# A change to a kernel

A Trainium2 kernel in raw Bass. Each change is traced through the code before it is run; then its result is given, and at the end why.

## The inputs

From the reference program:

~~~python
D_MODEL = 1024
BATCH = 1
SEQ = 256
DEPTH = 4
DEC_BATCH = 8
DEC_SEQ = 1
PAST_LEN = 256
PAGE_SIZE = 128
N_MIXERS = 3
N_RET_LAYERS = (DEPTH + 2) // 3
N_POOL_LAYERS = (DEPTH + 1) // 3
N_ATT_LAYERS = DEPTH // 3
RET_HEADS = 4
RET_DK = D_MODEL // RET_HEADS
RET_DV = 2 * D_MODEL // RET_HEADS
RET_CHUNK = 128
RET_IN = 2 * RET_HEADS * RET_DK + 2 * RET_HEADS * RET_DV
POOL_WINDOWS = (2, 4, 8, 16)
POOL_GROUPS = len(POOL_WINDOWS)
POOL_GW = D_MODEL // POOL_GROUPS
POOL_PREV = max(POOL_WINDOWS) - 1
ATT_GROUPS = ((128, 1), (512, 4), (2048, 16))
ATT_HEADS = 16
ATT_DH = D_MODEL // ATT_HEADS
ATT_IN = len(ATT_GROUPS) * 3 * ATT_HEADS * ATT_DH
FFN_HIDDEN = ((8 * D_MODEL + 3 * 256 - 1) // (3 * 256)) * 256
NORM_EPS = 1e-6
GN_EPS = 1e-5
NEG_INF = -1e30
kernel_name = 'hybrid_retention_pool_dilated_decoder_step'
_drawn_inputs = setup_inputs
def setup_inputs(seed: int = 0) -> dict:
    key = jax.random.key(seed)
    ks = jax.random.split(key, 16)
    d = D_MODEL
    def nrm(k, shape, scale=1.0):
        return jax.random.normal(k, shape, jnp.float32) * scale
    wb = [min(w, PAST_LEN) for (w, _) in ATT_GROUPS]
    return {
        'x_prompt': nrm(ks[0], (BATCH, SEQ, d)),
        'x_sample': nrm(ks[1], (DEC_BATCH, DEC_SEQ, d)),
        'state_ret': nrm(ks[2], (N_RET_LAYERS, DEC_BATCH, RET_HEADS, RET_DK, RET_DV)),
        'state_pool': nrm(ks[3], (N_POOL_LAYERS, DEC_BATCH, POOL_PREV, d)),
        'cache_kv_g0': nrm(ks[4], (N_ATT_LAYERS, DEC_BATCH, wb[0], 2, ATT_HEADS, ATT_DH)),
        'cache_kv_g1': nrm(ks[5], (N_ATT_LAYERS, DEC_BATCH, wb[1], 2, ATT_HEADS, ATT_DH)),
        'cache_kv_g2': nrm(ks[6], (N_ATT_LAYERS, DEC_BATCH, wb[2], 2, ATT_HEADS, ATT_DH)),
        'norm_gains': 1.0 + nrm(ks[7], (DEPTH, 4, d), 0.05),
        'w_in_ret': nrm(ks[8], (N_RET_LAYERS, d, RET_IN), d ** -0.5),
        'w_out_ret': nrm(ks[9], (N_RET_LAYERS, RET_HEADS * RET_DV, d), (RET_HEADS * RET_DV) ** -0.5),
        'w_grp_pool': nrm(ks[10], (N_POOL_LAYERS, POOL_GROUPS, POOL_GW, POOL_GW), POOL_GW ** -0.5),
        'scale_pool': 1.0 + nrm(ks[11], (N_POOL_LAYERS, d), 0.1),
        'w_in_attn': nrm(ks[12], (N_ATT_LAYERS, d, ATT_IN), d ** -0.5),
        'w_out_attn': nrm(ks[13], (N_ATT_LAYERS, d, d), d ** -0.5),
        'w_ffn_in': nrm(ks[14], (DEPTH, d, 2 * FFN_HIDDEN), d ** -0.5),
        'w_ffn_out': nrm(ks[15], (DEPTH, FFN_HIDDEN, d), FFN_HIDDEN ** -0.5),
    }
def setup_inputs(seed=0):
    import zlib
    import numpy as np
    out = dict(_drawn_inputs(seed))
    spreads = {}
    factors = {}
    for name, (base, spread) in spreads.items():
        noise = np.random.default_rng([zlib.crc32(name.encode()), seed]).standard_normal(out[name].shape)
        drawn = base * np.exp(spread * noise) if base else spread * noise
        out[name] = __import__('jax').numpy.asarray(drawn.astype(out[name].dtype))
    for name, factor in factors.items():
        out[name] = (out[name] * factor).astype(out[name].dtype)
    return out
~~~

## The kernel

This version passes the check below. Parts that the changes do not touch are left out, as marked.

~~~python
from contextlib import ExitStack
import numpy as np
import concourse.bass as bass
from concourse import mybir
F32 = mybir.dt.float32
F32R = mybir.dt.float32r
ALU = mybir.AluOpType
ACT = mybir.ActivationFunctionType
AX = mybir.AxisListType
P = 128
D = 1024
SEQ = 256
DECB = 8
T = SEQ + DECB
KD = D // P
# ... lines 16 to 18 left out
RH, RDK, RDV = 4, 256, 512
AH, ADH = 16, 64
# ... lines 21 to 25 left out
UC = 256
UMAX = 8 * UC
RAW = 3
SPL = 3
# ... lines 30 to 35 left out
def shape_tables():
# ... lines 37 to 56 left out
    at = 0
# ... lines 58 to 81 left out
def trunk(nc, io):
# ... lines 83 to 90 left out
    for sub in range(N_SUB):
# ... lines 92 to 125 left out
    NU = len(units)
    size = [int(np.prod(u.shape[1:])) for u in units]
    on_pool = []
    for sub in range(N_SUB):
        end = where[sub + 1, "in"] if sub + 1 < N_SUB else NU
# ... lines 131 to 137 stand in the diff
    pair_at = {}
    npair = 0
    for sub in range(N_SUB):
        pair_at[sub, "in"] = npair
        if sub % 2:
# ... lines 143 to 147 left out
        pair_at[sub, "out"] = npair
        npair += 4
    ret_subs = [s for s in range(0, N_SUB, 2) if s // 2 % 3 == 0]
    POOL_SUB, ATT_SUB = 2, 4
# ... lines 152 to 155 left out
    def gn_cols(h, late=False):
        if h < RH - 1:
            return slice(0, T)
        return slice(SEQ, T) if late else slice(0, SEQ)
    def gbase(sub):
        return KD * sub
# ... lines 162 to 164 left out
    with ctx:
        def sb(name, shape, dt=F32, stack=ctx):
            return stack.enter_context(nc.sbuf_tensor(name, shape, dt))
        def sem(name):
            return ctx.enter_context(nc.semaphore(name))
        acc = ctx.enter_context(nc.psum_tensor("acc", [P, 4, 512], F32))
        mix = ctx.enter_context(nc.psum_tensor("mix", [P, 4, 512], F32))
        raw = sb("raw", [P, RAW, UMAX])
        w_hi = sb("w_hi", [P, SPL, UMAX], F32R)
        w_lo = sb("w_lo", [P, SPL, UMAX], F32R)
# ... lines 175 to 177 left out
        g_hi_all = sb("g_hi", [P, KD, T + DECB], F32R)
        g_lo_all = sb("g_lo", [P, KD, T + DECB], F32R)
        g_hi, g_lo = g_hi_all[:, :, 0:T], g_lo_all[:, :, 0:T]
# ... lines 181 to 255 left out
        dPT = sq[:, 7, 64:128].rearrange("p (x n) -> p x n", x=2)
        nmax, lsum, rl = rstd_post[:, 0:2], rstd_post[:, 2:4], rstd_post[:, 4:6]
        qstage = sq[:, 7, 132:180].rearrange("p (t r) -> p t r", t=2)
        sc = (sc0, sc1)
# ... lines 260 to 268 stand in the diff
        raw_landed = [sem(f"raw_landed{i}") for i in range(RAW)]
        hi_split, lo_by_dve, lo_by_pool = sem("hi_split"), sem("lo_by_dve"), sem("lo_by_pool")
        unit_done, half_done, acc_read = sem("unit_done"), sem("half_done"), sem("acc_read")
        init_turned, init_read = sem("init_turned"), sem("init_read")
# ... lines 273 to 307 left out
        sc_done, sc_biased, max_ready, p_exp, rl_ready, p_ready = (
            sem("sc_done"), sem("sc_biased"), sem("max_ready"), sem("p_exp"), sem("rl_ready"), sem("p_ready"))
# ... lines 310 to 312 left out
        qb_done, qb_read, ds_ready, ds_turned, dmax_ready, dp_exp, dp_ready, dpt_done, dpt_ready, dpv_done, \
            dpv_read = (sem("qb_done"), sem("qb_read"), sem("ds_ready"), sem("ds_turned"), sem("dmax_ready"),
                        sem("dp_exp"), sem("dp_ready"), sem("dpt_done"), sem("dpt_ready"), sem("dpv_done"),
# ... lines 316 to 320 left out
        def _(sp):
# ... lines 322 to 331 left out
            for u in range(NU):
# ... lines 333 to 339 left out
                if u >= RAW:
                    v = u - RAW
                    sp.wait_ge(lo_by_pool if on_pool[v] else lo_by_dve, lo_count[v])
# ... lines 343 to 354 left out
        def _(act):
            A = nc.scalar.activation
            def hi(u):
                if u >= NU:
                    return
                act.wait_ge(raw_landed[u % RAW], 16 * (u // RAW + 1))
                if u >= SPL:
                    act.wait_ge(unit_done, u - SPL + 1)
                A(w_hi[:, u % SPL, 0:size[u]], raw[:, u % RAW, 0:size[u]], ACT.Copy).then_inc(hi_split, 1)
# ... lines 364 to 385 left out
            def post_square(sub, p):
                pair = pair_at[sub, "out"] + p
                if p < 3:
                    act.wait_ge(acc_read, pair + 1)
# ... lines 390 to 392 left out
                else:
                    A(warm[:], eps_rms, ACT.Sqrt)
                    for t in range(2):
                        if t == 0:
                            act.wait_ge(half_done, sums_at(sub))
                        else:
                            act.wait_ge(unit_done, out_end(sub))
                        A(sq[:, 6 + t, :], acc[:, 2 * (pair % 2) + t, 0:T], ACT.Square).then_inc(y_squared, 1)
            def post_std(sub):
                act.wait_ge(stat, 2 * sub + 2)
                A(std[:], mix[:, 0, 0:T], ACT.Sqrt, bias=eps_rms, scale=1.0 / D).then_inc(std_ready, 1)
                act.wait_ge(acc_read, pair_at[sub, "out"] + 4)
# ... lines 405 to 410 left out
            def first_norm():
                for k in range(KD):
                    act.wait_ge(init_read, k + 1)
                    A(g_hi[:, k, :], xT[:, k, :], ACT.Copy, scale=gains[:, k, 0:1]).then_inc(g_hi_ready, 1)
# ... lines 415 to 422 left out
            def ret_mixer(sub):
# ... lines 424 to 481 left out
                for h in range(RH):
                    gh, par = RH * r + h, h % 2
# ... lines 484 to 543 left out
                uo = where[sub, "out"]
# ... lines 545 to 572 left out
            def ffn(sub):
                lay = sub // 2
                u0, uo = where[sub, "in"], where[sub, "out"]
                p0 = pair_at[sub, "in"]
                for j in range(KF // 2):
# ... lines 578 to 600 left out
                    act.wait_ge(acc_read, p0 + 2 * j + 1)
# ... lines 602 to 625 left out
            def att_mixer(sub):
                u0, p0, uo = where[sub, "in"], pair_at[sub, "in"], where[sub, "out"]
# ... lines 628 to 641 left out
                def row_out(n):
                    quad, g, kv = n // 6, n // 2 % 3, n % 2
                    par = quad % 2
                    act.wait_ge(row_turned, n + 1)
                    dst = avrow[:, par, g] if kv else akrow
                    if kv == 0 and krows[0]:
                        act.wait_ge(kv_stored, 16 * krows[0])
                    if quad >= 2 and n % 6 == 0:
                        act.wait_ge(row_stored[par], 16 * 3 * (quad // 2))
                    if quad and n % 6 == 0:
                        act.wait_ge(srow_stored[1 - par], 16 * 6 * ((quad + 1) // 2))
                        act.wait_ge(new_k_in, 16 * 3 * quad)
                        act.wait_ge(new_v_in, 16 * 3 * quad)
                    A(dst, mix[:, 2, :].rearrange("p (c k) -> p c k", c=2), ACT.Copy)
                    A(srow[:, g, kv, :], mix[0:DECB, 3, 0:UC], ACT.Copy).then_inc(row_evac, 1)
                    act.wait_ge(row_evac, n + 1)
                    cols = slice(quad * UC, (quad + 1) * UC)
                    out = kv_p[g][0, 0].rearrange("w t h e -> w t (h e)")[:, kv, cols]
                    if g == 0:
                        src = dst[:, 1, :]
                    else:
                        out, src = out.rearrange("(c p) n -> p c n", p=P), dst
                    act.dma_start(out, src).then_inc(row_stored[par] if kv else kv_stored, 16)
                    if kv == 0:
                        krows[0] += 1
                    sout = kv_s[g][0, :, 0].rearrange("b t h e -> b t (h e)")[:, kv, cols]
                    act.dma_start(sout, srow[:, g, kv, :]).then_inc(srow_stored[par], 16)
                def exps(i):
                    n = 3 * P * (i % 2 + 1)
                    act.wait_ge(max_ready, i + 1)
                    A(sc[i % 2][:, 0:n], sc[i % 2][:, 0:n], ACT.Exp, bias=nmax[:, i % 2:i % 2 + 1],
                      accum_out=lsum[:, i % 2:i % 2 + 1]).then_inc(p_exp, 1)
                def scaled(i):
                    n = 3 * P * (i % 2 + 1)
                    act.wait_ge(rl_ready, i + 1)
                    A(sc[i % 2][:, 0:n], sc[i % 2][:, 0:n], ACT.Copy, scale=rl[:, i % 2:i % 2 + 1])\
                        .then_inc(p_ready, 1)
                def turned_out(i):
                    n = 3 * P * (i % 2 + 1)
                    act.wait_ge(pt_done, i + 1)
                    A(pT[:, 0:n], mix[:, 0:2, :].rearrange("p b n -> p (b n)")[:, 0:n], ACT.Copy)\
                        .then_inc(pt_ready, 1)
                def decode(quad, s):
                    if s == 0:
                        act.wait_ge(qr_turned, quad + 1)
                        A(qs[0:3 * DECB, :], mix[0:3 * DECB, 2, 0:UC], ACT.Copy).then_inc(qs_hi, 1)
                    if s <= 3:
                        act.wait_ge(tab_att, 16)
                        if quad or s:
                            act.wait_ge(qb_done, 8 * quad + 2 * s)
                        at = 9 * P + 2 * AH + 16 * s
                        A(qsel[:].rearrange("p b (j r) -> p (b j) r", j=8),
                          tatt[:, at:at + 16].unsqueeze(2).broadcast_to([P, 16, 16]), ACT.Copy).then_inc(qsel_ready, 1)
                    if s == 5:
                        act.wait_ge(dmax_ready, quad + 1)
                        A(dP, mix[0:32, 2, 0:2 * P], ACT.Exp, bias=dst[:, 0:1], accum_out=dst[:, 1:2])\
                            .then_inc(dp_exp, 1)
                def new_rows(quad, kv):
                    act.wait_ge(row_evac, 6 * quad + 5 + kv)
                    if quad:
                        if kv:
                            act.wait_ge(dpv_read, 2 * quad)
                        else:
                            act.wait_ge(qb_read, 8 * quad)
                    for g in range(3):
                        act.dma_start((kc, vc)[kv][NEW_ROW[g]:NEW_ROW[g] + 1, :, 1, :], srow[:, g, kv, :])\
                            .then_inc((new_k_in, new_v_in)[kv], 16)
                def ao_hi(k):
                    A(g_hi[:, k, :], y[:, k, :], ACT.Copy).then_inc(ao_hi_ready, 1)
                for n in range(36):
                    quad, s = n // 9, n % 9
                    if n:
                        hi(u0 + n + 2)
                    if quad:
                        decode(quad - 1, s)
                    if round_at(n - 1) is not None:
                        scaled(round_at(n - 1))
                    if n and (n - 1) % 3:
                        row_out(2 * ((n - 1) // 3) + (n - 1) % 3 - 1)
                    if s == 8:
                        new_rows(quad, 0)
                    if quad and s == 0:
                        new_rows(quad - 1, 1)
                    if round_at(n - 1) is not None:
# ... lines 726 to 755 stand in the diff
                    act.wait_ge(srow_stored[par], 16 * 12)
                post_std(sub)
            for sub in range(N_SUB):
                if sub:
                    pre_norm(sub)
# ... lines 761 to 766 left out
                elif sub == ATT_SUB:
# ... lines 768 to 770 left out
            for half in range(2):
# ... lines 772 to 775 left out
                A(srows_out[:, cols], acc[0:DECB, half, :], ACT.Copy).then_inc(fin_by_act, 1)
        @block.vector
        def _(dve):
# ... lines 779 to 788 left out
            def lo(u):
                if u >= NU or on_pool[u]:
                    return
                dve.wait_ge(hi_split, u + 1)
                TT(w_lo[:, u % SPL, 0:size[u]], raw[:, u % RAW, 0:size[u]],
                   w_hi[:, u % SPL, 0:size[u]].bitcast(F32), ALU.subtract).then_inc(lo_by_dve, 1)
            def pair_bank(pair):
                return acc[:, 2 * (pair % 2):2 * (pair % 2) + 2, 0:T]
            def g_rest(sub, k):
# ... lines 798 to 801 left out
                STT(g_lo[:, k, :], xT[:, k, :],
                    gains[:, k, 4 * (sub // 2) + kind:4 * (sub // 2) + kind + 1],
                    g_hi[:, k, :].bitcast(F32), ALU.mult, ALU.subtract).then_inc(g_lo_ready, 1)
            def pre_sum(sub):
                if sub == POOL_SUB:
                    return
                dve.wait_ge(x_squared, 4 * sub + 2)
                link(TT(sq[:, 0:2, :], sq[:, 0:2, :], sq[:, 2:4, :], ALU.add))
            def pre_rest(sub):
# ... lines 811 to 816 stand in the diff
            def post_evac(sub, p, u):
                if p == 3:
                    dve.wait_ge(y_squared, 5 * sub + 3)
                    TT(sq[:, 0:2, :], sq[:, 0:2, :], sq[:, 4:6, :], ALU.add).then_inc(post_summed, 1)
                pair = pair_at[sub, "out"] + p
                if p < 3:
                    dve.wait_ge(unit_done, u + 1)
                if p == 3:
                    for t in range(2):
                        dve.wait_ge(y_squared, 5 * sub + 4 + t)
                        ins = nc.vector.tensor_copy(y[:, 6 + t, :], acc[:, 2 * (pair % 2) + t, 0:T])
                    ins.then_inc(acc_read, 1)
                else:
                    nc.vector.tensor_copy(y[:, 2 * p:2 * p + 2, :], pair_bank(pair)).then_inc(acc_read, 1)
# ... lines 831 to 833 left out
            def post_update(sub):
# ... lines 835 to 837 left out
                done = {}
                def scaled(a, b):
                    dve.wait_ge(y_gained, 4 * sub + a // 2 + 1)
                    done[a] = mark(TT(y[:, a:b, :], y[:, a:b, :], wide(rstd_post[:], b - a), ALU.mult))
                def added(a, b):
                    dve.wait_ge(dve_step, done[a])
# ... lines 844 to 872 left out
            dve.wait_ge(init_read, KD)
# ... lines 874 to 878 left out
            def ret_mixer(sub):
# ... lines 880 to 902 left out
                def gn_center(h, late=False):
                    cols = gn_cols(h, late)
                    o = oT[:, h % 2, :, cols]
                    dve.wait_ge(gn_mu, 5 * r + h + late + 1)
                    STT(o, wide(mix[:, h // 3, cols], 4), -1.0 / RDV, o, ALU.mult, ALU.add).then_inc(gn_cent, 1)
                def gn_inverse(h, late=False):
                    cols = gn_cols(h, late)
                    dve.wait_ge(gn_std, 5 * r + h + late + 1)
# ... lines 911 to 917 left out
                for h in range(RH):
                    gh, par = RH * r + h, h % 2
                    ub, pb = u0 + 6 * h, pair_at[sub, "in"] + 6 * h
                    def evac(s):
                        dst = (rq[:, par], rk[:], rv[:, 0], rv[:, 1], gT[:, par, 0:2, :], gT[:, par, 2:4, :])[s]
                        dve.wait_ge(unit_done, ub + s + 1)
                        TT(dst, pair_bank(pb + s), wide(rstd_pre[:], 2), ALU.mult).then_inc(acc_read, 1)
                    for s in range(4):
# ... lines 926 to 933 left out
                        if s == 1:
                            dve.wait_ge(acc_read, pb + 2)
# ... lines 936 to 1003 left out
            def ffn(sub):
                lay = sub // 2
                u0, uo, p0 = where[sub, "in"], where[sub, "out"], pair_at[sub, "in"]
                for j in range(KF // 2):
# ... lines 1008 to 1017 left out
                    dve.wait_ge(unit_done, u0 + 2 * j + 2)
                    if n:
                        dve.wait_ge(hid_ready, n)
                    TT(up[:], pair_bank(p0 + 2 * j + 1), wide(rstd_pre[:], 2), ALU.mult).then_inc(acc_read, 1)
                    dve.wait_ge(acc_read, p0 + 2 * j + 2)
# ... lines 1023 to 1030 left out
            def pool_mixer(sub):
                u0, p0 = where[sub, "in"], pair_at[sub, "out"]
                def evac(g):
                    w = WINDOWS[g]
                    banks = acc[:, 2 * ((p0 + g) % 2):2 * ((p0 + g) % 2) + 2, :]
                    dve.wait_ge(unit_done, u0 + g + 1)
                    if g >= 2:
                        dve.wait_ge(pooled, g - 1)
                        dve.wait_ge(acc_read, p0 + g - 1)
                    link(TT(pad[:, g % 2, :, 16:], banks[:, :, 0:T], wide(rstd_pre[:], 2), ALU.mult))
                    STT(y[:, 2 * g:2 * g + 2, SEQ:T], pad[:, g % 2, :, 16 + SEQ:], 1.0 / w - 1.0,
                        banks[:, :, T:T + DECB], ALU.mult, ALU.add).then_inc(acc_read, 1)
# ... lines 1043 to 1065 left out
                TT(tail[:], tail[:], gains[:, :, 4 * (sub // 2):4 * (sub // 2) + 1]
                   .broadcast_to([P, KD, PREV + DECB]), ALU.mult).then_inc(tail_ready, 1)
                for j in (3, 4, 5):
                    lo(u0 + j)
            def att_mixer(sub):
                u0, p0, uo = where[sub, "in"], pair_at[sub, "in"], where[sub, "out"]
                s_first = slopes()[0]
                def pv_evac(i):
                    quad, hh, c = i // 8, i % 8 // 2, i % 2
                    a = 64 * (hh % 2)
                    dve.wait_ge(pv_done, i + 1)
                    nc.vector.tensor_copy(y[a:a + 64, 2 * quad + hh // 2, c * P:(c + 1) * P],
                                          mix[a:a + 64, 1, 2 * P:3 * P]).then_inc(pv_read, 1)
                def biased(i):
                    quad, hh, c = i // 8, i % 8 // 2, i % 2
                    n = 3 * P * (c + 1)
                    if i == 0:
                        dve.wait_ge(tab_att, 16)
                    dve.wait_ge(sc_done, i + 1)
                    STT(sc[i % 2][:, 0:n], TB[c], -float(s_first[4 * quad + hh]), scores_in(i)[:, 0:n],
                        ALU.mult, ALU.add).then_inc(sc_biased, 1)
                    dve.wait_ge(sc_biased, i + 1)
                    nc.vector.tensor_reduce(nmax[:, i % 2:i % 2 + 1], sc[i % 2][:, 0:n], AX.X, ALU.max,
                                            negate=True).then_inc(max_ready, 1)
                def inverse(i):
                    dve.wait_ge(p_exp, i + 1)
                    nc.vector.reciprocal(rl[:, i % 2:i % 2 + 1], lsum[:, i % 2:i % 2 + 1]).then_inc(rl_ready, 1)
                def decode(q, s):
# ... lines 1094 to 1122 left out
                def decode_end(q, s):
                    if s == 5:
                        dve.wait_ge(dp_exp, q + 1)
                        link(nc.vector.reciprocal(dst[:, 2:3], dst[:, 1:2]))
                        TS(dP, dP, dst[:, 2:3], None, ALU.mult).then_inc(dp_ready, 1)
                    if s >= 7:
                        t = s - 7
                        dve.wait_ge(dpv_done, 2 * q + t + 1)
                        for half in range(2):
                            a = 64 * half
                            src = mix[a:a + 64, 3, 320 + 32 * t:352 + 32 * t].rearrange("p (b h) -> p b h", h=4)
                            ins = nc.vector.tensor_copy(y[a:a + 64, 2 * q + t, SEQ:T], src[:, :, 2 * t + half])
                        ins.then_inc(dpv_read, 1)
                def ao_lo(k):
                    dve.wait_ge(ao_hi_ready, k + 1)
                    TT(g_lo[:, k, :], y[:, k, :], g_hi[:, k, :].bitcast(F32), ALU.subtract).then_inc(ao_lo_ready, 1)
                for n in range(36):
                    quad, s = n // 9, n % 9
                    if quad:
                        decode(quad - 1, s)
                    if round_at(n - 1) is not None:
                        inverse(round_at(n - 1))
                    if n:
                        lo(u0 + n + 2)
                    if quad:
                        decode_end(quad - 1, s)
                    par, g, kind = quad % 2, s // 3, s % 3
                    dve.wait_ge(unit_done, u0 + n + 1)
                    if kind == 0:
                        STT(aq[:, par, g], pair_bank(p0 + n), ADH ** -0.5, wide(rstd_pre[:], 2),
                            ALU.mult, ALU.mult).then_inc(acc_read, 1)
                    else:
                        TT(ak[:, par, g] if kind == 1 else av, pair_bank(p0 + n),
                           wide(rstd_pre[:], 2), ALU.mult).then_inc(acc_read, 1)
                    if s == 7:
                        dve.wait_ge(acc_read, p0 + n)
                        if quad:
                            dve.wait_ge(qr_turned, quad)
                        nc.vector.tensor_copy(qstage.rearrange("p t (g b) -> p g t b", g=3),
                                              aq[:, par, :, :, SEQ:T]).then_inc(q_staged, 1)
                    if round_at(n - 2) is not None:
# ... lines 1164 to 1183 stand in the diff
                    lo(uo + p + 2)
                    post_evac(sub, p, uo + p)
            for sub in range(N_SUB):
                if sub % 2:
                    ffn(sub)
                elif sub == POOL_SUB:
                    pool_mixer(sub)
                elif sub == ATT_SUB:
# ... lines 1192 to 1200 left out
        def _(pool):
            TT = nc.gpsimd.tensor_tensor
            def lo(u):
                if u >= NU or not on_pool[u]:
                    return
                pool.wait_ge(hi_split, u + 1)
                TT(w_lo[:, u % SPL, 0:size[u]], raw[:, u % RAW, 0:size[u]],
                   w_hi[:, u % SPL, 0:size[u]].bitcast(F32), ALU.subtract).then_inc(lo_by_pool, 1)
            def ret_mixer(sub):
                r = ret_subs.index(sub)
                u0 = where[sub, "in"]
                if r:
                    pool.wait_ge(unit_done, u0)
# ... lines 1214 to 1243 left out
            for sub in range(N_SUB):
# ... lines 1245 to 1249 left out
                elif sub == ATT_SUB:
                    pool.wait_ge(lo_by_pool, lo_count[where[sub, "in"] + 1])
                    pool.wait_ge(unit_done, where[sub, "in"])
# ... lines 1253 to 1264 left out
        def _(pe):
            MM, TR = nc.tensor.matmul, nc.tensor.transpose
            def proj(u, pair, x_hi, x_lo, ks, first=True, last=True, ready=None, at=0,
                     done=True, between=()):
                between = dict(enumerate(between))
# ... lines 1270 to 1272 left out
                pe.wait_ge(hi_split, u + 1)
                if first and pair >= 2:
                    pe.wait_ge(acc_read, pair - 1)
# ... lines 1276 to 1278 left out
                for t, k in order:
# ... lines 1280 to 1282 left out
                    out, wh = acc[:, 2 * (pair % 2) + t, 0:T], w_hi[:, u % SPL, o:o + P]
# ... lines 1284 to 1286 left out
                pe.wait_ge(lo_by_pool if on_pool[u] else lo_by_dve, lo_count[u])
# ... lines 1288 to 1293 left out
                if done:
                    ins.then_inc(unit_done, 1)
            def proj_two(sub):
                u, pair = where[sub, "in"], pair_at[sub, "in"]
                pe.wait_ge(hi_split, u + 2)
                if pair:
                    pe.wait_ge(acc_read, pair)
                for k in range(KD):
# ... lines 1302 to 1304 left out
                    for i in range(2):
                        for t in range(2):
                            out, wh = acc[:, 2 * ((pair + i) % 2) + t, 0:T], w_hi[:, (u + i) % SPL, k * UC + t * P:
# ... lines 1308 to 1310 left out
                    for i in range(2):
                        if k == 0:
                            pe.wait_ge(lo_by_pool if on_pool[u + i] else lo_by_dve, lo_count[u + i])
# ... lines 1314 to 1317 left out
                        if k == KD - 1:
                            ins.then_inc(unit_done, 1)
            def proj_last(u, pair, x_hi, x_lo, ks, first):
                pe.wait_ge(hi_split, u + 1)
                pe.wait_ge(lo_by_pool if on_pool[u] else lo_by_dve, lo_count[u])
                if first:
                    pe.wait_ge(acc_read, pair - 1)
                for t in range(2):
                    out = acc[:, 2 * (pair % 2) + t, 0:T]
                    for k in range(len(ks)):
                        wh = w_hi[:, u % SPL, k * UC + t * P:k * UC + t * P + P]
                        MM(out, wh, x_hi[:, ks[k], :], start=first and k == 0, stop=False)
                        MM(out, wh, x_lo[:, ks[k], :], start=False, stop=False)
                    for k in range(len(ks)):
                        ins = MM(out, w_lo[:, u % SPL, k * UC + t * P:k * UC + t * P + P], x_hi[:, ks[k], :],
                                 start=False, stop=(k == len(ks) - 1))
                    ins.then_inc(unit_done if t else half_done, 1)
            def column_sums(parts, signal):
                for j, (src, wait) in enumerate(parts):
                    if wait:
                        pe.wait_ge(*wait)
                    ins = MM(mix[:, 0, 0:T], ones, src, start=(j == 0), stop=(j == len(parts) - 1))
# ... lines 1340 to 1343 left out
            def post_stat(sub):
                if sub == POOL_SUB:
                    column_sums([(sq[:, k, :], (y_squared, 5 * sub + (1, 1, 2, 2, 3, 3, 4, 5)[k])) for k in range(KD)],
                                stat)
                    pe.wait_ge(tail_ready, 1)
                    for k in range(KD):
                        ins = TR(mix[0:PREV + DECB, 2 + k // 4, (k % 4) * P:(k % 4 + 1) * P], tail[:, k, :], ident)
                    ins.then_inc(tail_turned, 1)
                    return
                column_sums([(sq[:, 0, :], (post_summed, sums_at(sub))), (sq[:, 1, :], None),
# ... lines 1354 to 1360 stand in the diff
                if k >= 4:
                    pe.wait_ge(init_read, k - 3)
                if k == 4:
                    pe.wait_ge(in_rest, 16)
# ... lines 1365 to 1369 left out
            def proj_first():
                for u in range(2):
                    pe.wait_ge(hi_split, u + 1)
                    for k in range(KD):
                        pe.wait_ge(g_lo_ready, k + 1)
                        for t in range(2):
                            out, wh = acc[:, 2 * u + t, 0:T], w_hi[:, u, k * UC + t * P:k * UC + t * P + P]
                            MM(out, wh, g_hi[:, k, :], start=(k == 0), stop=False)
                            MM(out, wh, g_lo[:, k, :], start=False, stop=False)
                pre_stat(0)
                for u in range(2):
                    pe.wait_ge(lo_by_pool if on_pool[u] else lo_by_dve, lo_count[u])
                    for t in range(2):
                        for k in range(KD):
                            ins = MM(acc[:, 2 * u + t, 0:T], w_lo[:, u, k * UC + t * P:k * UC + t * P + P],
                                     g_hi[:, k, :], start=False, stop=(k == KD - 1))
                    ins.then_inc(unit_done, 1)
            def ret_mixer(sub):
# ... lines 1388 to 1418 left out
                def gn_mean(h, late=False):
                    if h < 3 or late:
                        pe.wait_ge(os_ready, RH * r + h + 1)
                    pe.wait_ge(gn_sum, 5 * r + h + late + 1)
                    gn_sum_of(h, late, 2, gn_mu)
                def gn_variance(h, late=False):
                    pe.wait_ge(gn_sq, 5 * r + h + late + 1)
                    gn_sum_of(h, late, 4, gn_var)
                for h in range(RH):
                    gh, par = RH * r + h, h % 2
                    ub, pb = u0 + 6 * h, pair_at[sub, "in"] + 6 * h
                    for s in range(6):
# ... lines 1431 to 1444 left out
                        if s == 2:
                            pe.wait_ge(acc_read, pb + 2)
# ... lines 1447 to 1462 left out
                        if s == 4:
                            pe.wait_ge(acc_read, pb + 4)
# ... lines 1465 to 1502 left out
                uo, po = where[sub, "out"], pair_at[sub, "out"]
# ... lines 1504 to 1508 left out
                proj(uo, po, ro_hi, ro_lo, first_half, last=False,
                     between=(lambda: sample(24), lambda: second(25, gn_mean), lambda: sample(26)))
                sample(27)
                proj(uo + 1, po + 1, ro_hi, ro_lo, first_half, last=False,
                     between=(lambda: sample(28), lambda: second(29, gn_variance), lambda: sample(30)))
                sample(31)
                pe.wait_ge(ro_lo_ready, 5 * r + 3)
                proj(uo + 2, po, ro_hi, ro_lo, pieces[0], first=False, last=False, done=False,
                     between=(lambda: query(30), None, lambda: query(31)))
                proj(uo + 3, po + 1, ro_hi, ro_lo, pieces[0], first=False, last=False, done=False,
                     between=(lambda: gn_mean(3, True), None, lambda: gn_variance(3, True)))
# ... lines 1520 to 1522 left out
                for p in (2, 3):
                    for j in range(2):
                        if (p, j) == (3, 1):
                            proj_last(uo + 7, po + 3, ro_hi, ro_lo, list(range(8, 16)), first=False)
                        else:
                            proj(uo + 2 * p + j, po + p, ro_hi, ro_lo, list(range(8 * j, 8 * j + 8)),
                                 first=(j == 0), last=(j == 1))
            def ffn(sub):
                lay = sub // 2
                u0, uo = where[sub, "in"], where[sub, "out"]
                p0, po = pair_at[sub, "in"], pair_at[sub, "out"]
# ... lines 1534 to 1550 left out
            def pool_mixer(sub):
                u0, p0 = where[sub, "in"], pair_at[sub, "out"]
                def group(g):
                    u, pair, width = u0 + g, p0 + g, T + DECB
                    pe.wait_ge(hi_split, u + 1)
                    pe.wait_ge(acc_read, pair - 1)
                    for k in range(2):
                        pe.wait_ge(g_lo_ready, gbase(sub) + 2 * g + k + 1)
                        for t in range(2):
                            out = acc[:, 2 * (pair % 2) + t, 0:width]
                            wh = w_hi[:, u % SPL, k * UC + t * P:k * UC + t * P + P]
                            MM(out, wh, g_hi_all[:, 2 * g + k, :], start=(k == 0), stop=False)
                            MM(out, wh, g_lo_all[:, 2 * g + k, :], start=False, stop=False)
                    pe.wait_ge(lo_by_pool if on_pool[u] else lo_by_dve, lo_count[u])
# ... lines 1565 to 1569 left out
                    ins.then_inc(unit_done, 1)
# ... lines 1571 to 1576 left out
            def att_mixer(sub):
                u0, p0 = where[sub, "in"], pair_at[sub, "in"]
                uo, po = where[sub, "out"], pair_at[sub, "out"]
                turned, scored = [0], [0]
                def banks_free():
                    if turned[0]:
                        pe.wait_ge(row_evac, turned[0])
                    if scored[0]:
                        pe.wait_ge(sc_biased, min(scored[0], 25))
                def decode_read(q, s):
                    if s == 0:
                        pe.wait_ge(qs_ready, q + 1)
                    elif s <= 4:
                        pe.wait_ge(qb_read, 8 * q + 2 * s)
                    elif s == 5:
                        pe.wait_ge(dp_exp, q + 1)
                    elif s == 6:
                        pe.wait_ge(dpt_ready, q + 1)
                    else:
                        pe.wait_ge(dpv_read, 2 * q + s - 6)
                def turn_rows(m):
                    quad, g, kind = m // 9, m % 9 // 3, m % 3
                    src = ak[:, quad % 2, g] if kind == 1 else av
                    pe.wait_ge(acc_read, p0 + m + 1)
                    banks_free()
                    for t in range(2):
                        for c in range(2):
                            TR(mix[:, 2, c * UC + t * P:c * UC + (t + 1) * P], src[:, t, c * P:(c + 1) * P], ident)
                        ins = TR(mix[0:DECB, 3, t * P:(t + 1) * P], src[:, t, SEQ:T], ident)
                    ins.then_inc(row_turned, 1)
                    turned[0] += 1
                def values(i):
                    quad, hh, c = i // 8, i % 8 // 2, i % 2
                    pe.wait_ge(pt_ready, i + 1)
                    if i:
                        pe.wait_ge(pv_read, i)
                    pe.wait_ge(row_evac, 6 * (quad + 1))
                    t = hh // 2
                    blocks = [(g, kb) for g in range(3) for kb in range(c + 1)]
                    for n, (g, kb) in enumerate(blocks):
                        ins = MM(mix[:, 1, 2 * P:3 * P], avrow[:, quad % 2, g, kb, t * P:(t + 1) * P],
                                 pT[:, n * P:(n + 1) * P], start=(n == 0), stop=(n == len(blocks) - 1))
                    ins.then_inc(pv_done, 1)
                def turn_probs(i):
                    n = 3 * (i % 2 + 1)
                    pe.wait_ge(p_ready, i + 1)
                    if i:
                        pe.wait_ge(pt_ready, i)
                    for j in range(n):
                        if j == 4:
                            pe.wait_ge(pv_read, i)
                        ins = TR(mix[:, j // 4, (j % 4) * P:(j % 4 + 1) * P], sc[i % 2][:, j * P:(j + 1) * P], ident)
                    ins.then_inc(pt_done, 1)
                def scores(i):
                    quad, hh, c = i // 8, i % 8 // 2, i % 2
                    a, t = 64 * (hh % 2), hh // 2
                    n = (c + 1) * P
                    if i <= 24:
                        banks_free()
# ... lines 1636 to 1651 stand in the diff
                        for t in range(2):
                            ins = TR(mix[0:3 * DECB, 2, t * P:(t + 1) * P], qstage[:, t], ident)
                        ins.then_inc(qr_turned, 1)
                    if s == 1:
                        pe.wait_ge(qs_ready, q + 1)
                    if 1 <= s <= 4:
                        pe.wait_ge(qsel_ready, 4 * q + s)
                        for b in (2 * s - 2, 2 * s - 1):
                            MM(mix[:, 2 + b % 2, 0:UC], qsel[:, b % 2, 6 * 16:6 * 16 + 1].broadcast_to([P, P]), qs[:],
                               start=True, stop=True)
                            MM(mix[:, 2 + b % 2, UC:2 * UC], qsel[:, b % 2, :], qs[:], start=True, stop=True)\
# ... lines 1663 to 1669 left out
                        pe.wait_ge(dp_ready, q + 1)
                        for x in range(2):
                            ins = TR(mix[:, 3, 2 * P + 32 * x:2 * P + 32 * x + 32], dP[:, x * P:(x + 1) * P],
                                     ident[0:32, 0:32])
                        ins.then_inc(dpt_done, 1)
# ... lines 1675 to 1686 stand in the diff
                    quad, s = n // 9, n % 9
# ... lines 1688 to 1695 stand in the diff
                        turn_rows(n - 1)
                    if round_at(n - 2) is not None:
                        values(round_at(n - 2))
                    if round_at(n - 1) is not None:
# ... lines 1700 to 1722 stand in the diff
                    ffn(sub)
                elif sub == POOL_SUB:
                    pool_mixer(sub)
                elif sub == ATT_SUB:
                    att_mixer(sub)
# ... lines 1728 to 1730 left out
                if sub + 1 < N_SUB:
                    for j in range(14):
                        MM(mix[:, 1, 0:P], ident, ones, start=True, stop=True)
            for half in range(2):
                pe.wait_ge(x_new, x_at(N_SUB, 4 * half + 3))
                for c in range(3):
                    for k in range(4):
# ... lines 1738 to 1740 left out
                        else:
                            ins = TR(acc[0:DECB, half, k * P:(k + 1) * P], xT[:, kk, SEQ:T], ident)
# ... lines 1743 to 1764 left out
~~~

## The check

Each version is built for the chip and then run in the instruction-level simulator with its race detector on. The run must end, and the outputs must be finite and agree with the reference within bounds. A version can fail by a data race, a semaphore race, a deadlock, NaN or inf, wrong values, a read of memory that it has not written, or a refusal by the build. The simulator fills memory that was never written with NaN and refuses most reads of bytes that still belong to an earlier tile.

## Change 1, to the kernel above

~~~diff
--- before.py
+++ after.py
@@ -131,7 +131,7 @@
         whole = sub % 2 == 0 and sub // 2 % 3 == 0
         after = sub % 2 == 1 and sub // 2 % 3 == 0
         pooled, next_pooled = sub == 2, sub == 3
-        on_pool += [n == 0 if next_pooled and n < 2 else
+        on_pool += [n == 0 if next_pooled and n < 2 else sub > 0 and u % 2 == 1 if n < 2 and not after else
                     u % 2 == 1 or ((whole or pooled) and n >= 2) or (after and n < 2)
                     for n, u in enumerate(range(where[sub, "in"], end))]
     lo_count = [sum(on_pool[v] == on_pool[u] for v in range(u + 1)) for u in range(NU)]
@@ -260,9 +260,12 @@
         TB = (tatt[:, 0:3 * P], tatt[:, 3 * P:9 * P])
         def round_at(n):
             m = n - 8
-            return 8 * (m // 9) + m % 9 if m >= 0 and m % 9 < 8 else None
+            return 8 * (m // 9) + m % 9 if 0 <= m < 36 and m % 9 < 8 else None
+        def out_k_at(n):
+            return {38: 0, 39: 1, 40: 2, 41: 3, 43: 4, 44: 5}.get(n)
         def scores_in(i):
-            wide_bank = mix[:, 2:4, :] if i <= 24 else acc[:, 2 * (i % 2):2 * (i % 2) + 2, :]
+            late = (pair_at[ATT_SUB, "out"] + 1) % 2
+            wide_bank = mix[:, 2:4, :] if i <= 24 else acc[:, 2 * late:2 * late + 2, :]
             return wide_bank.rearrange("p b n -> p (b n)")
         dbias = tatt[:, 9 * P:9 * P + 2 * AH].rearrange("p (x h) -> p x h", x=2)
         in_x, in_rest, in_tab = sem("in_x"), sem("in_rest"), sem("in_tab")
@@ -726,30 +729,32 @@
                         turned_out(round_at(n - 1))
                     if round_at(n) is not None:
                         exps(round_at(n))
-                row_out(23)
-                new_rows(3, 1)
-                decode(3, 0)
-                for i in range(24, 32):
-                    if i == 24:
-                        scaled(24)
-                    if i < 31:
-                        exps(i + 1)
-                        scaled(i + 1)
-                    turned_out(i)
-                    if i == 24:
+                for n in range(36, 45):
+                    decode(3, n - 36)
+                    if round_at(n - 1) is not None:
+                        scaled(round_at(n - 1))
+                    if n == 36:
+                        row_out(23)
+                        new_rows(3, 1)
                         act.wait_ge(unit_done, u0 + 36)
                         act.wait_ge(pv_read, 24)
                         act.wait_ge(dpv_read, 6)
-                    if i < 30:
-                        ao_hi(i - 24)
-                    decode(3, i - 23)
+                    if round_at(n - 1) is not None:
+                        turned_out(round_at(n - 1))
+                    if 37 <= n < 43:
+                        ao_hi(n - 37)
+                    if round_at(n) is not None:
+                        exps(round_at(n))
+                    if n == 43:
+                        hi(uo + 2)
                 act.wait_ge(kv_stored, 16 * 12)
                 act.wait_ge(pv_read, 32)
                 act.wait_ge(dpv_read, 8)
                 for k in (6, 7):
                     ao_hi(k)
                 for p in range(4):
-                    hi(uo + p + 2)
+                    if p:
+                        hi(uo + p + 2)
                     post_square(sub, p)
                 for par in range(2):
                     act.wait_ge(row_stored[par], 16 * 6)
@@ -811,6 +816,8 @@
                 if sub != POOL_SUB:
                     dve.wait_ge(x_squared, 4 * sub + 3)
                     TT(sq[:, 0:2, :], sq[:, 0:2, :], sq[:, 4:6, :], ALU.add).then_inc(pre_summed, 1)
+                if sub == 0:
+                    lo(1)
                 lo(where[sub, "in"] + 2)
                 dve.wait_ge(std_ready, 2 * sub + 1)
                 link(nc.vector.reciprocal(rstd_pre[:], std[:]))
@@ -1164,20 +1171,17 @@
                         pv_evac(round_at(n - 2))
                     if round_at(n) is not None:
                         biased(round_at(n))
-                inverse(24)
-                decode(3, 0)
-                for i in range(24, 32):
-                    if i < 31:
-                        biased(i + 1)
-                    if i > 24:
-                        pv_evac(i - 1)
-                    if i < 31:
-                        inverse(i + 1)
-                    decode(3, i - 23)
-                    decode_end(3, i - 23)
-                    if 25 <= i <= 30:
-                        ao_lo(i - 25)
-                pv_evac(31)
+                for n in range(36, 45):
+                    if round_at(n - 1) is not None:
+                        inverse(round_at(n - 1))
+                    decode(3, n - 36)
+                    if round_at(n - 2) is not None:
+                        pv_evac(round_at(n - 2))
+                    decode_end(3, n - 36)
+                    if 37 <= n < 43:
+                        ao_lo(n - 37)
+                    if round_at(n) is not None:
+                        biased(round_at(n))
                 for k in (6, 7):
                     ao_lo(k)
                 for p in range(4):
@@ -1354,7 +1358,7 @@
                              (sq[:, 6, :], (y_squared, 5 * sub + 4)), (sq[:, 7, :], (y_squared, 5 * sub + 5))], stat)
             KK = list(range(KD))
             pe.wait_ge(in_tab, 16)
-            for j in range(8):
+            for j in range(4):
                 MM(mix[:, 3, 0:P], ident, ones, start=True, stop=True)
             pe.wait_ge(in_x, 64)
             for k in range(KD):
@@ -1636,16 +1640,14 @@
                         pe.wait_ge(acc_read, p0 + 9 * quad + 8)
                     else:
                         pe.wait_ge(acc_read, p0 + 36)
-                        if i >= 27:
-                            pe.wait_ge(sc_biased, i - 1)
+                        pe.wait_ge(sc_biased, i)
                     for g in range(3):
                         at = g * n
                         ins = MM(scores_in(i)[:, at:at + n], aq[a:a + 64, quad % 2, g, t, c * P:(c + 1) * P],
                                  ak[a:a + 64, quad % 2, g, t, 0:n], start=True, stop=True)
                     ins.then_inc(sc_done, 1)
                     scored[0] += 1
-                def decode(q, s):
-                    par = q % 2
+                def decode(q, s, parts=(0, 1)):
                     banks_free()
                     if s == 0:
                         pe.wait_ge(q_staged, q + 1)
@@ -1675,12 +1677,13 @@
                     if s >= 7:
                         t = s - 7
                         pe.wait_ge(dpt_ready, q + 1)
-                        for b in range(DECB):
+                        for b in [4 * part + j for part in parts for j in range(4)]:
                             out = mix[:, 3, 320 + 32 * t + 4 * b:324 + 32 * t + 4 * b]
                             for x in range(2):
                                 ins = MM(out, vc[:, b, x, t * P:(t + 1) * P], dPT[:, x, 4 * b:4 * b + 4],
                                          start=(x == 0), stop=(x == 1))
-                        ins.then_inc(dpv_done, 1)
+                        if 1 in parts:
+                            ins.then_inc(dpv_done, 1)
                 def ao_wait(k):
                     pe.wait_ge(ao_lo_ready, k + 1)
                 for n in range(36):
@@ -1688,8 +1691,9 @@
                     if n == 0:
                         proj_two(sub)
                     elif n > 1:
+                        split = (lambda: decode(quad - 1, s, (0,)), lambda: decode(quad - 1, s, (1,)))
                         proj(u0 + n, p0 + n, g_hi, g_lo, KK,
-                             between=(lambda: decode(quad - 1, s),) if quad else ())
+                             between=split if quad and s >= 7 else (lambda: decode(quad - 1, s),) if quad else ())
                     if quad:
                         decode_read(quad - 1, s)
                     if n and (n - 1) % 3:
@@ -1700,23 +1704,44 @@
                         turn_probs(round_at(n - 1))
                     if round_at(n) is not None:
                         scores(round_at(n))
-                turn_rows(35)
-                decode(3, 0)
-                for i in range(24, 32):
-                    if i < 31:
-                        scores(i + 1)
-                    if i > 24:
-                        values(i - 1)
-                    turn_probs(i)
-                    decode_read(3, i - 24)
-                    decode(3, i - 23)
+                def out_part(p, ks, last=False):
+                    u, pair = uo + p, po + p
+                    pe.wait_ge(hi_split, u + 1)
+                    pe.wait_ge(lo_by_pool if on_pool[u] else lo_by_dve, lo_count[u])
+                    pe.wait_ge(acc_read, pair - 1)
+                    for k in ks:
+                        ao_wait(k)
+                        for t in range(2):
+                            out, at = acc[:, 2 * (pair % 2) + t, 0:T], k * UC + t * P
+                            wh = w_hi[:, u % SPL, at:at + P]
+                            MM(out, wh, g_hi[:, k, :], start=(k == 0), stop=False)
+                            MM(out, wh, g_lo[:, k, :], start=False, stop=False)
+                        for t in range(2):
+                            at = k * UC + t * P
+                            ins = MM(acc[:, 2 * (pair % 2) + t, 0:T], w_lo[:, u % SPL, at:at + P], g_hi[:, k, :],
+                                     start=False, stop=(k == KD - 1))
+                    if last:
+                        ins.then_inc(unit_done, 1)
+                for n in range(36, 45):
+                    if n == 36:
+                        turn_rows(35)
+                    decode(3, n - 36, (0,) if n >= 43 else (0, 1))
+                    if out_k_at(n) is not None:
+                        out_part(0, [out_k_at(n)])
+                    if n >= 43:
+                        decode(3, n - 36, (1,))
+                    if round_at(n - 2) is not None:
+                        values(round_at(n - 2))
+                    if round_at(n - 1) is not None:
+                        turn_probs(round_at(n - 1))
+                    decode_read(3, n - 36)
+                    if round_at(n) is not None:
+                        scores(round_at(n))
                 pe.wait_ge(sc_biased, 32)
-                proj(uo, po, g_hi, g_lo, [0, 1, 2, 3], last=False, ready=ao_wait, done=False)
-                values(31)
-                proj(uo, po, g_hi, g_lo, [4, 5], first=False, last=False, ready=ao_wait, at=4, done=False)
-                proj(uo, po, g_hi, g_lo, [6, 7], first=False, ready=ao_wait, at=6)
-                for p in (1, 2):
-                    proj(uo + p, po + p, g_hi, g_lo, KK)
+                out_part(1, range(6))
+                out_part(0, (6, 7), last=True)
+                out_part(1, (6, 7), last=True)
+                proj(uo + 2, po + 2, g_hi, g_lo, KK)
                 proj_last(uo + 3, po + 3, g_hi, g_lo, KK, first=True)
             for sub in range(N_SUB):
                 if sub % 2:
~~~

### Trace

1. The hunks in order.
- `on_pool`: new branch for `n < 2 and not after`; affects `lo_count`, `lo_by_dve`, `lo_by_pool`.
- `round_at` gets an upper bound, `out_k_at` is new, and `scores_in` moves all late scores to one pair of `acc` banks.
- ACT tail: loop over n = 36..44 in place of rounds 24..31; moves `row_out(23)`, `new_rows(3, 1)`, `decode(3, 0)`, `ao_hi` and `hi(uo + 2)`.
- DVE `pre_rest`: `lo(1)` at sub 0.
- DVE tail: same n loop for `inverse`, `decode`, `pv_evac`, `decode_end`, `ao_lo`, `biased`.
- PE, after `pe.wait_ge(in_tab, 16)`: warm-up matmuls in `mix` bank 3 go from 8 to 4.
- PE `scores`: waits `sc_biased, i` always when i > 24.
- PE `decode`: `par` removed, `parts` added, `dpv_done` only with part 1; split use inside `proj`.
- PE tail: `out_part`, n loop, new order of output projections.

2. Does the `on_pool` branch move more than unit 1? For n < 2 outside `after` and `next_pooled`, the old value was `u % 2 == 1`. The new one is `sub > 0 and u % 2 == 1`. Only sub 0, u = 1 differs: it goes to DVE. `lo_count` is recomputed from the list, so the waits in PE, SP and Pool follow. DVE `lo(1)` waits `hi_split` 2 and raises `lo_by_dve`. PE `proj_first` waits `hi_split` 2 before `pre_stat(0)`, and `pre_summed` is raised before `lo(1)`, so no ring forms through `std_ready`. The call of `lo(0)` is in left-out lines; the unit order 0, 1 is plausible and cannot be read here.

3. `round_at` by hand: n = 35 gives m = 27, round 24; n = 36 gives 25; n = 42 gives 31; n = 43 gives m % 9 = 8, None; n = 44 gives m = 36, None. `round_at(n - 2)` at n = 36 is None, at n = 37 is 24, at n = 44 is 31. Every round from 24 to 31 is scored, turned and multiplied once. The schedule covers the work.

4. Do the late scores collide with the output sums? Pairs before attention, on the visible structure: 24 + 4, 22 + 4, 0 + 4, 22 + 4, giving p0 = 84 and po = 120. So `late` = 1 and the scores use `acc` banks 2 and 3, while `out_part(0)` uses banks 0 and 1. Scores for i = 25 wait `acc_read, p0 + 36` and `sc_biased, 25`; i = 31 waits `sc_biased, 31`. Round i therefore writes only after DVE has read round i - 1. `out_part(1)` writes banks 2 and 3 after `pe.wait_ge(sc_biased, 32)`. The banks stay apart in time.

5. Accumulation in `out_part(0)`: `start=(k == 0)` occurs once, at n = 38, separately for each t and so each bank. Later k come at 39, 40, 41, 43, 44, then 6 and 7. No other writer touches banks 0 and 1 in between, so the PSUM page's warning about a second `first_mm` in an open group does not apply. `ao_wait(0)` at n = 38 needs DVE `ao_lo(0)` at n = 37, which needs ACT `ao_hi(0)` at n = 37. That ordering holds if the loop runs.

6. `hi(uo + 2)` on ACT at n = 43 waits `unit_done, uo`, meaning unit uo - 1 is finished, and the slot is the same modulo 3. `out_part` reads uo and uo + 1 only. The later loop skips p = 0, so the split happens once and `hi_split` stays in step.

7. Split `decode`: for s >= 7 the b values are 0..3 then 4..7, each a closed x = 0, 1 group in `mix` bank 3. `dpv_done` rises once, with part 1. Bank 3 is not handed to DVE before that. Whether left-out lines of `decode` still use `par` cannot be seen.

8. Fewer warm-up matmuls change no value in view; they write only scratch in `mix` bank 3.

9. Now the entry of the tail, n = 36, engine by engine. PE runs `turn_rows(35)` first. Row turns so far: m from 0 to 34 with m % 3 nonzero is 23, so `turned[0]` was 23. `turn_rows(35)` waits for `row_evac` 23 and `sc_biased` 25, writes `mix` banks 2 and 3, raises `row_turned` to 24 and sets `turned[0]` to 24.
Next PE calls `decode(3, 0, (0, 1))`. Its first line is `banks_free()`, which now executes `pe.wait_ge(row_evac, 24)`. Only after that do the transposes from `qstage` run, ending with `ins.then_inc(qr_turned, 1)`, the fourth increment.

10. Who raises `row_evac` to 24? Only `row_out` on ACT does: `A(srow[...]).then_inc(row_evac, 1)`. Calls 0..22 occur in the n < 36 loop, since n = 35 issues row 2 * 11 + 1 - 1 = 22. Call 23 is in the new tail under `if n == 36`.

11. What stands before it on ACT? The loop body begins with `decode(3, n - 36)`, so `decode(3, 0)`. With s == 0 that executes `act.wait_ge(qr_turned, quad + 1)`, which is `qr_turned` >= 4. Then comes `scaled(24)`, then `row_out(23)`.
ACT's program order therefore puts the wait for `qr_turned` 4 ahead of the only increment taking `row_evac` to 24. PE puts the wait for `row_evac` 24 ahead of the only increment taking `qr_turned` to 4.

12. Could another increment break this? `qr_turned` rises once per quad, in PE `decode` with s == 0; quads 0, 1, 2 give 3. The removed ACT lines had `row_out(23)`, `new_rows(3, 1)`, then `decode(3, 0)`, matching PE's `turn_rows(35)` then `decode(3, 0)`.
In the main loop ACT also calls `decode` before `row_out`, but there PE's `decode` runs inside `proj`, before `turn_rows(n - 1)`. At n = 27 it asks only for rows already evacuated. The new ACT tail keeps the main-loop order and the PE tail does not.

13. DVE cannot release either side: its tail has `inverse(24)` and then its own `decode(3, 0)`, and it raises neither semaphore. No timing changes this, because both queues stop at a wait in program order.

14. Weighing: units, banks, score rounds and split decode hold on the printed lines; the possible leftover `par` is unseen. The certain fault is the two-engine ring at n = 36 of attention: ACT holds at `qr_turned` 4 and PE at `row_evac` 24. The forecast is a hang before any output projection of that sublayer.

Verdict before the run: it deadlocks (chance of passing: 3 in 100).

### Result

The version deadlocked.

~~~text
DeadlockException: Deadlock detected!
simulate(): machine quiescent with 22 timeline(s) still parked — deadlock:
  core 0 I-14968: parked on SemWait { wait: SyncWait { sync_type: semaphore, id: 194, ant_name: Some("row_evac"), wait_mode: sem_ge_imm, wait_value: Some(24), wait_reg: None }, receive_overhead_ns: 12 }
  core 0 I-2220: parked on SemWait { wait: SyncWait { sync_type: semaphore, id: 212, ant_name: Some("qr_turned"), wait_mode: sem_ge_imm, wait_value: Some(4), wait_reg: None }, receive_overhead_ns: 8 }
  core 0 I-381: parked on SemWait { wait: SyncWait { sync_type: semaphore, id: 107, ant_name: Some("lo_by_dve"), wait_mode: sem_ge_imm, wait_value: Some(60), wait_reg: None }, receive_overhead_ns: 0 }
  core 0 I-4865: parked on SemWait { wait: SyncWait { sync_type: semaphore, id: 213, ant_name: Some("qs_hi"), wait_mode: sem_ge_imm, wait_value: Some(4), wait_reg: None }, receive_overhead_ns: 7 }
  core 0 I-6120: parked on SemWait { wait: SyncWait { sync_type: semaphore, id: 106, ant_name: Some("hi_split"), wait_mode: sem_ge_imm, wait_value: Some(152), wait_reg: None }, receive_overhead_ns: 35 }
[cut]
~~~

## Trying a fix

Steps 9 to 11 found it. The cut message shows `row_evac` 24, awaited by PE in `banks_free`, and `qr_turned` 4, awaited by ACT in `decode(3, 0)`; `qs_hi` 4 follows from ACT's stop. ACT must run `row_out(23)` first; moving PE's turn would also need its read wait moved.

~~~diff
--- before.py
+++ after.py
@@ -730,4 +730,6 @@
                     if round_at(n) is not None:
                         exps(round_at(n))
+                row_out(23)
+                new_rows(3, 1)
                 for n in range(36, 45):
                     decode(3, n - 36)
@@ -735,6 +737,4 @@
                         scaled(round_at(n - 1))
                     if n == 36:
-                        row_out(23)
-                        new_rows(3, 1)
                         act.wait_ge(unit_done, u0 + 36)
                         act.wait_ge(pv_read, 24)
~~~

`row_out(23)` needs only `row_turned` 24, raised before PE's `decode(3, 0)`, and `new_rows(3, 1)` needs `dpv_read` 6 from the main loop. `row_evac` 24 then lets PE raise `qr_turned` to 4. The printed waits for n = 36 to 44 form no further ring, and `out_part` finds its units split and its banks free. The tail has not run yet, so a race there or in a left-out part of `decode` could still show; passing is likely. Chance of passing: 84 in 100.

The patched version passed the check.

The run passed, so the tail from n = 36 to 44 now ends with outputs in bounds, though not run on a chip. The patch cures the ring and restores the order `row_out(23)`, `new_rows(3, 1)`, `decode(3, 0)` of the kernel before the change. The loops for n = 36 to 44 stay on all three engines; only these two calls now stand ahead of ACT's loop. By the printed lines only `row_out(23)` had to move, since `new_rows(3, 1)` raises nothing that PE awaits before it raises `qr_turned` to 4. A patch that moves `row_out(23)` alone was not run.

## Why change 1 failed

The rule comes from the code: each queue stops at its wait in program order, so an increment that another engine awaits must not stand behind a wait which that engine, directly or through another engine, releases only after it has received that increment. Before the change, `row_out(23)` stood ahead of `decode(3, 0)` on ACT and protected these lines. A chip would hang too (not run), since the hang page of the Trainium skill lists an unsatisfiable set of semaphore waits as a cause.

The trace in hindsight. The forecast was right, and by the real cause. Steps 9 to 11 decided it, and their counts of row turns and evacuations hold. Recounts agree on the visible structure: p0 = 84, po = 120, `late` = 1, rounds 25 to 31 at n = 36 to 42.

Step 2 rests on a left-out `lo(0)` call, step 4 on left-out pair counts, and step 7 leaves a possible use of `par` in left-out lines. Step 13 speaks for a DVE `decode` that is not printed. The patched version keeps these changes and passes, so the doubts on `lo(0)`, `par`, the split `decode` and the bank plan are settled for the check.

To carry over. When a tail is folded into a loop, or calls are reordered in another way, compare on all the engines involved the order of the waits and the increments that release them. A helper such as `banks_free()` waits for the latest row turned, so on the evacuating engine the evacuation of that row must stand before any wait on what the other engine raises after that helper.
